# A change to a kernel

A Trainium2 kernel in raw Bass for eight cores. Each change is traced through the code before it is run; then its result is given, and at the end why.

## The inputs

From the reference program:

~~~python
D_MODEL = 1024
BATCH = 8
SEQ = 2048
DEPTH = 1
DEC_BATCH = 128
DEC_SEQ = 8
D_MIX = D_MODEL
D_SSD = D_MIX // 2
SSD_HEAD_DIM = 64
N_SSD_HEADS = D_SSD // SSD_HEAD_DIM
SSD_STATE = 128
SSD_GROUPS = 2
CONV_W = 4
CONV_DIM = D_SSD + 2 * SSD_GROUPS * SSD_STATE
SSD_CHUNK = 64
D_GLA = D_MIX - D_SSD
N_GLA_HEADS = 4
GLA_DV = D_GLA // N_GLA_HEADS
GLA_DK = GLA_DV // 2
GLA_RANK = 16
GLA_GATE_NORMALIZER = 16.0
GLA_CHUNK = 64
D_FF = 2816
EPS = 1e-6
SSD_SPLITS = (D_SSD, CONV_DIM, N_SSD_HEADS)
GLA_SPLITS = (N_GLA_HEADS * GLA_DK, N_GLA_HEADS * GLA_DK, D_GLA, D_GLA, GLA_RANK)
IN_COLS = sum(SSD_SPLITS) + sum(GLA_SPLITS)
def setup_inputs(seed: int = 0) -> dict:
    key = jax.random.key(seed)
    ks = jax.random.split(key, 32)
    nrm = jax.random.normal
    f32 = jnp.float32
    x_prompt = nrm(ks[0], (BATCH, SEQ, D_MODEL), f32)
    x_sample = nrm(ks[1], (DEC_BATCH, DEC_SEQ, D_MODEL), f32)
    state_ssd = 0.3 * nrm(ks[2], (DEPTH, DEC_BATCH, N_SSD_HEADS, SSD_HEAD_DIM, SSD_STATE), f32)
    state_conv = nrm(ks[3], (DEPTH, DEC_BATCH, CONV_W - 1, CONV_DIM), f32)
    state_gla = 0.3 * nrm(ks[4], (DEPTH, DEC_BATCH, N_GLA_HEADS, GLA_DK, GLA_DV), f32)
    g_ffn1 = 1.0 + 0.05 * nrm(ks[5], (DEPTH, D_MODEL), f32)
    w_ffn1_in = nrm(ks[6], (DEPTH, D_MODEL, 2 * D_FF), f32) * D_MODEL ** -0.5
    w_ffn1_out = nrm(ks[7], (DEPTH, D_FF, D_MODEL), f32) * D_FF ** -0.5
    g_mix = 1.0 + 0.05 * nrm(ks[8], (DEPTH, D_MODEL), f32)
    w_in = nrm(ks[9], (DEPTH, D_MODEL, IN_COLS), f32) * D_MODEL ** -0.5
    conv_w = nrm(ks[10], (DEPTH, CONV_W, CONV_DIM), f32) * CONV_W ** -0.5
    conv_b = 0.02 * nrm(ks[11], (DEPTH, CONV_DIM), f32)
    dt0 = jnp.exp(jax.random.uniform(ks[12], (DEPTH, N_SSD_HEADS), f32, np.log(1e-3), np.log(1e-1)))
    dt_bias = dt0 + jnp.log(-jnp.expm1(-dt0))
    a_log = jnp.log(jax.random.uniform(ks[13], (DEPTH, N_SSD_HEADS), f32, 1.0, 16.0))
    d_skip = 1.0 + 0.1 * nrm(ks[14], (DEPTH, N_SSD_HEADS), f32)
    g_ssd_norm = 1.0 + 0.05 * nrm(ks[15], (DEPTH, D_SSD), f32)
    w_gk2 = nrm(ks[16], (DEPTH, GLA_RANK, N_GLA_HEADS * GLA_DK), f32) * GLA_RANK ** -0.5
    b_gk = 0.1 * nrm(ks[17], (DEPTH, N_GLA_HEADS * GLA_DK), f32)
    g_gla_norm = 1.0 + 0.05 * nrm(ks[18], (DEPTH, GLA_DV), f32)
    w_out = nrm(ks[19], (DEPTH, D_MIX, D_MODEL), f32) * D_MIX ** -0.5
    g_ffn2 = 1.0 + 0.05 * nrm(ks[20], (DEPTH, D_MODEL), f32)
    w_ffn2_in = nrm(ks[21], (DEPTH, D_MODEL, 2 * D_FF), f32) * D_MODEL ** -0.5
    w_ffn2_out = nrm(ks[22], (DEPTH, D_FF, D_MODEL), f32) * D_FF ** -0.5
    g_final = 1.0 + 0.05 * nrm(ks[23], (D_MODEL,), f32)
    return {'x_prompt': x_prompt, 'x_sample': x_sample, 'state_ssd': state_ssd,
            'state_conv': state_conv, 'state_gla': state_gla, 'g_ffn1': g_ffn1,
            'w_ffn1_in': w_ffn1_in, 'w_ffn1_out': w_ffn1_out, 'g_mix': g_mix, 'w_in': w_in,
            'conv_w': conv_w, 'conv_b': conv_b, 'dt_bias': dt_bias, 'a_log': a_log,
            'd_skip': d_skip, 'g_ssd_norm': g_ssd_norm, 'w_gk2': w_gk2, 'b_gk': b_gk,
            'g_gla_norm': g_gla_norm, 'w_out': w_out, 'g_ffn2': g_ffn2,
            'w_ffn2_in': w_ffn2_in, 'w_ffn2_out': w_ffn2_out, 'g_final': g_final}
~~~

## The kernel

This version passes the check below. Parts that the changes do not touch are left out, as marked.

~~~python
import numpy as np
import concourse.bass as bass
import concourse.mybir as mybir
from contextlib import ExitStack
from concourse.bass_utils import run_bass_kernel_spmd
F32 = mybir.dt.float32
BF16 = mybir.dt.bfloat16
AF = mybir.ActivationFunctionType
ALU = mybir.AluOpType
NCORES = 8
D = 1024
KC = 8
# ... lines 13 to 17 left out
NT = NCH * 128
# ... lines 19 to 25 left out
PV_G1, PV_GM, PV_G2, PV_GF = 0, 8, 16, 24
# ... lines 27 to 34 left out
NPV = 738
# ... lines 36 to 58 left out
def make_pvec(inp):
    pv = np.zeros((128, NPV), np.float32)
# ... lines 61 to 123 left out
        self.e, self.sem, self.seen = e, sem, {}
    def wait_ge(self, name, value):
        if value > self.seen.get(name, 0):
            self.seen[name] = value
            self.e.wait_ge(self.sem[name], value)
NR = 6
# ... lines 130 to 136 stand in the diff
BASE = [0, 1152]
CHUNKS = [list(range(0, 9)), list(range(9, 17))]
def tile_chunks(h, ti):
    t0, n = TILES[h][ti]
    return list(range(t0 // 128, (t0 + n) // 128))
# ... lines 142 to 149 left out
def norm(j, h, ti):
    return [("NS", j, h, ti), ("N1", j, h, ti)] + [("N2", j, h, ti, kc) for kc in range(8)]
def ahead(units, nrm, gap):
    if not nrm:
        return units
    return nrm[:1] + units[:gap - 1] + weave(units[gap - 1:], nrm[1:])
# ... lines 156 to 162 stand in the diff
    nt = NTILE[h]
    out, m0 = [], 0
    for g, G in enumerate(GROUPS):
# ... lines 166 to 184 left out
def proj_units(h, norms, nxt):
    nt = NTILE[h]
    out = []
    for ti in range(nt):
        v = [("TM", h, "v", c) for c in tile_chunks(h, ti)]
        q = [("QK", h, b, ti) for b in range(2)]
        part = [("GD", h, ti)] + v[:2] + [("GK", h, ti, 0), ("GK", h, ti, 1)] + v[2:]
# ... lines 192 to 198 stand in the diff
    xb = [(cc, ti) for cc in range(8) for ti in range(nt)]
    zg = [("TM", h, w, c) for w in "zg" for c in CHUNKS[h]]
    late = [u for u in zg if nxt and u[3] >= 4]
    other = [("QK", h, b, ti) for b in (2, 3) for ti in range(nt)] + [u for u in zg if u not in late]
    done = 0
    n = len(xb)
    for k in range(n + 3):
        if k == 0:
            out.append(("XH", h) + xb[0])
        if k < n:
            out += [("XB", h) + xb[k], ("XT", h) + xb[k] + (0,)]
        if 2 <= k < n + 2:
            out.append(("XT", h) + xb[k - 2] + (2,))
        if 1 <= k < n + 1:
            out.append(("XT", h) + xb[k - 1] + (1,))
        if k + 1 < n and xb[k + 1][1] == 0:
# ... lines 215 to 224 stand in the diff
        if k >= n:
            out += late[:1]
# ... lines 227 to 235 stand in the diff
    s.append([("SQb", 15), ("LDv", 1)])
    s.append([("y0", 0), ("LDxc", 1)])
    s.append([("tz", 0), ("o4a", 0), ("LDz", 1)])
    s.append([("ssq", 0), ("o4b", 0)])
    s.append([("mty", 0), ("mtg", 0), ("LDg", 1)])
    s.append([("mix", 0), ("zero", 1)])
    return s
# ... lines 243 to 253 stand in the diff
        cs = chunk_slots(p, ps[i + 1] if i + 1 < len(ps) else None)
        for k, steps in enumerate(cs):
            at = start + i * offset + k
            while len(slots) <= at:
                slots.append([])
            slots[at] = slots[at] + steps
# ... lines 260 to 273 left out
def merge(units, slots):
# ... lines 275 to 282 left out
    for s in slots[k:]:
        out += s
    return out
SPACING, SOON = 9000, 16
def make_order():
    nA, nB = NTILE
# ... lines 289 to 295 stand in the diff
    k = pu.index(("XH", 1, 0, 0))
    o += merge(u + pu[:k], rec_slots(0, 8)) + pu[k:]
    o += [("LD" + w, CHUNKS[1][0]) for w in ("a", "qkb", "xc", "z", "v", "g")]
    o += wo_units(0, lambda ti: norm(2, 0, ti))
    u = ffn_units(1, 0, lambda ti: norm(2, 0, nA - 1) if ti == 0 else [], none)
# ... lines 301 to 305 left out
    for ti in range(nA):
# ... lines 307 to 327 left out
class Plan:
    def __init__(self, order):
        self.order, self.at = [], {}
        self.bank_rel = []
        self.slots, self.slot_rel = [], []
        self.xready, self.xn, self.xfree, self.gready, self.gfree = {}, {}, {}, {}, {}
# ... lines 334 to 340 stand in the diff
        slot_of, first_use, last_use = {}, {}, {}
        self.kinds = {}
        xread = [0] * 9
        gread = 0
        rread = ("dv", 0)
        y1pe = 0
        hdv = {}
        def take(i, kind, ring, until):
            b = ring[turn[kind] % len(ring)]
            turn[kind] += 1
            if b in (0, 1, 2) and u[0] not in ("Y2",) and u[1] == 1 and b not in self.states:
                self.states[b] = last[b]
                last[b] = None
                i["states"] = i.get("states", []) + [b]
            i.setdefault(kind, []).append((b, last.get(b)))
            if kind == "ob":
                self.stores[b] += 1
                if u[0] in ("QK", "GA", "XF", "TM", "AT"):
                    self.kinds[(u[1], "a" if u[0] == "AT" else "qkb" if u[0] in ("QK", "GA") else "xc" if u[0] == "XF" else u[2])] = list(self.stores)
                until = ("ob%s" % b, 16 * self.stores[b])
            last[b] = until
# ... lines 362 to 369 left out
        for u in order:
# ... lines 371 to 390 left out
            elif k == "N2":
                j, h, ti, kc = u[1:]
                i["rs"] = self.at[("N1", j, h, ti)]["ac"] + 2
                i["sq"] = self.at[("N1", j, h, ti)]["pe"] + 1
                i["xfree"] = max(xread[b] for b in cols_of(h, ti))
                c["dv"] += 1
                rread = ("dv", c["dv"])
                self.xn.setdefault((j, h, ti), []).append(c["dv"])
# ... lines 399 to 407 stand in the diff
                i["gfree"] = gread
                base = f * FSLOTS
                src = base + m + 4 * g
# ... lines 411 to 445 left out
                ti = u[3] if k in ("XB", "QK") else u[2] if k == "GD" else [t for t in range(NTILE[h]) if u[3] in tile_chunks(h, t)][0]
# ... lines 447 to 520 left out
            elif k == "DE":
                i["du"] = self.dt_ready[CHUNKS[u[1]][0]]
                self.bank_rel.append(("ac", c["ac"] + (5 if u[1] == 0 else 4)))
                c["pe"] += 1
                c["ac"] += 5 if u[1] == 0 else 4
                for ch in CHUNKS[u[1]]:
# ... lines 527 to 538 stand in the diff
                self.slot_rel[s] = c["pe"]
                last_use[s] = u
                first_use.setdefault(s, u)
        self.order = spread(self.order, self.slots, first_use, last_use)
        self.total = c
def build():
    nc = bass.Bass("TRN2", target_bir_lowering=False)
    P = Plan(make_order())
# ... lines 547 to 573 left out
    with es:
        def sb(name, cols, dt=F32):
            return es.enter_context(nc.sbuf_tensor("b_" + name, [128, cols], dt))[:]
        def v3(ap, a):
            return ap.rearrange("p (a b) -> p a b", a=a)
        xT = v3(sb("x", 8 * NT), 8)
# ... lines 580 to 586 left out
        pv = sb("pv", NPV)
# ... lines 588 to 603 left out
        rstd = sb("rstd", 512)
        buf = [sb("buf%d" % i, 512) for i in range(NOB)]
        xg = gTroom[:, 0:4608].bitcast(F32).rearrange("p (j t) -> p j t", j=2)
        gd = gTroom[:, 4608:6912].bitcast(F32)
# ... lines 608 to 610 left out
        xc = v3(sb("xc", 1024, BF16), 8)
        qkb = sb("qkb", 768).rearrange("p (w b t) -> p w b t", w=3, b=2)
        zs = sb("zs", 512)
        gs = sb("gs", 512)
        vt = sb("vt", 512, BF16)
        dtT = v3(sb("dtT", NCH * 8), NCH)
        E3 = v3(sb("E3", NCH * 24), NCH)
# ... lines 618 to 624 stand in the diff
        decv = v3(dec, 8)
        xs = sb("xs", 512, BF16)
        Bt = sb("Bt", 256, BF16)
# ... lines 628 to 648 left out
        S = [carve(512, F32), carve(512, F32), ST] + buf[0:2]
# ... lines 650 to 669 left out
        sem = {n: es.enter_context(nc.semaphore("s_" + n)) for n in names}
# ... lines 671 to 674 left out
        def xtile(h, ti):
            t0, n = TILES[h][ti]
            return t0, n, slice(t0, t0 + n), slice(t0 - BASE[h], t0 - BASE[h] + n)
        def rowpos(h, ti):
            t0 = TILES[h][ti][0]
# ... lines 680 to 689 left out
        with nc.Block() as block:
            @block.tensor
            def _(e):
                at = Waiter(e, sem)
                def mm(out, lhsT, rhs, start=True, stop=True):
                    return e.matmul(out, lhsT=lhsT, rhs=rhs, start=start, stop=stop)
# ... lines 696 to 708 left out
                def N1(i, j, h, ti):
                    t0, n, gsl, xsl = xtile(h, ti)
                    at.wait_ge("onesb", 1)
                    sums(i, (lambda kc: sqm[:, kc, 0:n]) if (j, h) == (0, 1) else (lambda kc: X[:, kc, xsl]), n)
                def Y1(i, h, ti):
                    n = xtile(h, ti)[1]
                    sums(i, lambda kc: sqm[:, kc, 0:n], n)
                def FA(i, f, h, g, m, ti):
                    t0, n, gsl, xsl = xtile(h, ti)
# ... lines 718 to 724 left out
                def FB(i, f, h, g, dc, ti):
                    t0, n, gsl, xsl = xtile(h, ti)
# ... lines 727 to 734 left out
                def fm(i, h, blk, ti, rows, w, step, c0):
                    t0, n, gsl, xsl = xtile(h, ti)
# ... lines 737 to 741 left out
                def GD(i, h, ti):
                    fm(i, h, 0, ti, 40, weights(i["slot"]), 40, 0)
                def XB(i, h, cc, ti):
                    fm(i, h, cc, ti, 128, weights(i["slot"]), 128, (cc % 2) * 1024)
                def QK(i, h, blk, ti):
                    fm(i, h, blk, ti, 128, weights(i["slot"]), 128, (blk % 2) * 1024)
                def GK(i, h, ti, j):
                    t0, n, gsl, xsl = xtile(h, ti)
                    at.wait_ge("wgk", 16)
                    at.wait_ge("ac", i["gd"])
                    mm(bank(i["pe"])[:, 0:n], wgk2[0:16, j * 128:j * 128 + 128], gd[0:16, xsl]).then_inc(sem["pe"], 1)
                def DT(i, h):
                    b = bank(i["pe"])
                    at.wait_ge("ac", i["gd"])
# ... lines 756 to 759 left out
                def DE(i, h):
                    cs = CHUNKS[h]
                    n = len(cs)
                    b = bank(i["pe"])
                    at.wait_ge("dv", i["du"])
                    for k, m in enumerate((TRI, UU, OO)):
# ... lines 766 to 774 stand in the diff
                def AT(i, h, c):
                    b = bank(i["pe"])
                    at.wait_ge("dv", i["du"])
                    for k, ch_ in enumerate(CHUNKS[h][c:c + 4]):
                        x = mm(b[0:8, 128 * k:128 * k + 128], dtA[:, c + k, :], TRI[min(ch_, 1)])
                    x.then_inc(sem["pe"], 1)
                def TM(i, h, w, c):
# ... lines 782 to 789 left out
                def WO(i, h, dc, ti):
                    t0, n, gsl, xsl = xtile(h, ti)
# ... lines 792 to 794 left out
                    at.wait_ge("mix", cs[-1] + 1)
                    c0 = cs[0] - CHUNKS[h][0]
                    for kc in range(8):
# ... lines 798 to 804 stand in the diff
                        x = mm(Rk[2][:, 128 + 128 * g:256 + 128 * g], xc[:, 4 + g, :], xc[:, 6 + g, :])
                    x.then_inc(sem["gtm"], 1)
                def xst(p):
                    at.wait_ge("t1", 2 * p)
                    at.wait_ge("SGn", 2 * (p - 1))
                    for cc in range(6):
                        x = e.transpose(R3b[:, cc * 128:cc * 128 + 128], xc[:, cc, :], identb)
                    x.then_inc(sem["xsm"], 1)
                def yin(p, b):
# ... lines 814 to 833 left out
                def att(p):
# ... lines 835 to 845 left out
                def om(p):
# ... lines 847 to 854 left out
                    x.then_inc(sem["om"], 1)
# ... lines 856 to 861 left out
                def mix(p):
# ... lines 863 to 870 left out
                def om0(p):
# ... lines 872 to 875 left out
                def SQb(q):
# ... lines 877 to 897 left out
                    for h in range(4):
                        x = mm(Rk[2][64 * (h % 2):64 * (h % 2) + 64, (h // 2) * 128:(h // 2) * 128 + 128],
                               km[i][:, h * 64:h * 64 + 64], vt[:, h * 128:h * 128 + 128])
                    x.then_inc(sem["sgu"], 1)
                def y0(p):
# ... lines 903 to 909 stand in the diff
                    elif u[0] in rec:
                        rec[u[0]](*u[1:])
            @block.scalar
            def _(e):
                at = Waiter(e, sem)
                def act(out, in_, func, **kw):
                    return e.activation(out=out, in_=in_, func=func, **kw)
                def squares(i, h, ti, dst):
                    t0, n, gsl, xsl = xtile(h, ti)
                    for kc in range(8):
                        at.wait_ge("xk%d" % kc if (h, ti) == (0, 0) else xsem[(h, min(ti, NTILE[h] - 1))], 16)
                        at.wait_ge("dv", i["xr"][kc])
                        act(dst(kc), xT[:, kc, gsl], AF.Square).then_inc(sem["ac"], 1)
                def NS(i, j, h, ti):
                    t0, n, gsl, xsl = xtile(h, ti)
# ... lines 925 to 927 left out
                    else:
                        at.wait_ge("pe", i["xfree"])
                        squares(i, h, ti, lambda kc: X[:, kc, xsl])
                def YS(i, h, ti):
                    n = xtile(h, ti)[1]
# ... lines 933 to 938 stand in the diff
                    at.wait_ge(*i["rstd"])
                    at.wait_ge("init", 1)
                    act(rstd[:, 0:n], Dk[i["pe"] % 4][:, 0:n], AF.Ln, bias=epst, scale=1.0 / D).then_inc(sem["ac"], 1)
                    at.wait_ge("ac", i["ac"] + 1)
                    act(rstd[:, 0:n], rstd[:, 0:n], AF.Exp, scale=-0.5).then_inc(sem["ac"], 1)
                def N1(i, j, h, ti):
                    rsqrt(i, h, ti)
                def Y1(i, h, ti):
                    rsqrt(i, h, ti)
                def free(i, kind, k=0):
                    b, until = i[kind][k]
                    if b in i.get("states", []):
                        last_stores(at, b)
                    if until:
                        at.wait_ge(*until)
                    return buf[b]
                def FA(i, f, h, g, m, ti):
# ... lines 956 to 958 left out
                    act(t[:, 0:n], Dk[i["pe"] % 4][:, 0:n], AF.Tanh, scale=0.5).then_inc(sem["ac"], 1)
                def GD(i, h, ti):
                    t0, n, gsl, xsl = xtile(h, ti)
                    at.wait_ge("pe", i["pe"] + 1)
                    e.copy(out=gd[0:40, xsl], in_=Dk[i["pe"] % 4][0:40, 0:n]).then_inc(sem["ac"], 1)
                def GA(i, h, ti):
                    t0, n, gsl, xsl = xtile(h, ti)
                    ls = []
                    for j in range(2):
                        ls.append(free(i, "th", j)[:, 0:n])
                        at.wait_ge("dv", i["xg"][j])
                        act(ls[j], xg[:, j, xsl], AF.Abs).then_inc(sem["ac"], 1)
                    for j in range(2):
                        at.wait_ge("ac", i["ac"] + 1 + j)
                        act(ls[j], ls[j], AF.Exp, scale=-1.0).then_inc(sem["ac"], 1)
                    for j in range(2):
                        at.wait_ge("ac", i["ac"] + 3 + j)
                        act(ls[j], ls[j], AF.Ln, bias=1.0).then_inc(sem["ac"], 1)
                def AX(i):
                    al = pv[:, PV_ALOG:PV_ALOG + 8]
                    at.wait_ge("pvec", 16)
                    act(al, al, AF.Exp).then_inc(sem["ac"], 1)
                def DU(i, h):
# ... lines 982 to 984 left out
                    act(d, dtT[:, cs[0]:cs[-1] + 1, :], AF.Abs).then_inc(sem["ac"], 1)
                    at.wait_ge("ac", i["ac"] + 1)
                    act(d, d, AF.Exp, scale=-1.0).then_inc(sem["ac"], 1)
                    at.wait_ge("ac", i["ac"] + 2)
                    act(d, d, AF.Ln, bias=1.0).then_inc(sem["ac"], 1)
                def DE(i, h):
# ... lines 991 to 994 left out
                    for k in range(3):
                        act(E3[:, cs[0]:cs[-1] + 1, 8 * k:8 * k + 8], v3(b[:, 72 * k:72 * k + 8 * n], n), AF.Exp).then_inc(sem["ac"], 1)
                    act(nac[:, cs[0]:cs[-1] + 1, :], v3(b[:, 0:8 * n], n), AF.Copy, scale=-1.0).then_inc(sem["ac"], 1)
                    if h == 0:
                        act(decS, b[:, 256:384], AF.Exp).then_inc(sem["ac"], 1)
                def AT(i, h, c):
                    n = 128 * len(CHUNKS[h][c:c + 4])
                    o = free(i, "ob")
                    at.wait_ge("pe", i["pe"] + 1)
                    e.copy(out=o[0:8, 0:n], in_=Dk[i["pe"] % 4][0:8, 0:n]).then_inc(sem["ac"], 1)
# ... lines 1005 to 1011 stand in the diff
                    w = pv[:, PV_CW + 24 + cc:PV_CW + 25 + cc]
                    cb = pv[:, PV_CB + cc:PV_CB + cc + 1]
# ... lines 1014 to 1016 left out
                        e.copy(out=rowS[cc % 2][:, :, 3:11], in_=b[:, 0:128].rearrange("p (s t) -> p s t", s=16)).then_inc(sem["ac"], 1)
                    e.copy(out=row[cc % 2][:, o + 3:o + 3 + n - s], in_=b[:, s:n]).then_inc(sem["ac"], 1)
                    if s:
                        act(a[:, 0:128], b[:, 0:128], AF.Identity, scale=w, bias=cb).then_inc(sem["ac"], 1)
                    act(a[:, s:n], b[:, s:n], AF.Identity, scale=w, bias=cb).then_inc(sem["ac"], 1)
                def XF(i, h, cc, ti):
# ... lines 1023 to 1025 left out
                    act(o[:, 0:n], buf[i["pa"][0][0]][:, 0:n], AF.Silu).then_inc(sem["ac"], 1)
                def QK(i, h, blk, ti):
# ... lines 1028 to 1030 left out
                    act(o[:, 0:n], Dk[i["pe"] % 4][:, 0:n], AF.Copy, scale=0.125 if blk < 2 else 1.0).then_inc(sem["ac"], 1)
                def TM(i, h, w, c):
# ... lines 1033 to 1036 left out
                        e.copy(out=o.bitcast(BF16)[:, 0:512], in_=b).then_inc(sem["ac"], 1)
                    else:
                        act(o, b, AF.Silu).then_inc(sem["ac"], 1)
                def gq1(p):
# ... lines 1041 to 1047 left out
                    if p == 0:
                        at.wait_ge("pe", N1F["pe"] + 1)
                        at.wait_ge("outs", 16)
                        act(eq, b, AF.Exp, scale=1.0 / 16.0).then_inc(sem["eq"], 1)
                        act(ek, b, AF.Exp, scale=-1.0 / 16.0).then_inc(sem["ek"], 1)
                        act(decG, b.rearrange("p b (s t) -> p b s t", t=8)[:, :, :, 7], AF.Exp, scale=1.0 / 16.0).then_inc(sem["decG"], 1)
                    else:
                        at.wait_ge("bp", p)
                        act(eq, ek, AF.Exp, scale=1.0 / 16.0).then_inc(sem["eq"], 1)
                        act(ek, ek, AF.Exp, scale=-1.0 / 16.0).then_inc(sem["ek"], 1)
                        act(sm, b.rearrange("p b (s t) -> p b s t", t=64)[:, :, :, 63], AF.Exp, scale=1.0 / 16.0).then_inc(sem["sm"], 1)
                def seg(p):
                    at.wait_ge("yi", p)
                    at.wait_ge("R", p + 1)
                    at.wait_ge("ac", P.dec_ready[p])
                    for h in range(8):
                        x = act(decv[:, h, :], bca[:, h * 128:h * 128 + 128], AF.Exp, bias=nac[:, p, h:h + 1])
                        if h % 4 == 3:
                            x.then_inc(sem["decT"], 1)
                def xst(p):
# ... lines 1068 to 1079 left out
                def att(p):
# ... lines 1081 to 1085 left out
                def o4a(p):
# ... lines 1087 to 1090 left out
                    at.wait_ge("om", p)
# ... lines 1092 to 1103 left out
                def mix(p):
# ... lines 1105 to 1112 left out
                    e.copy(out=mixed[:, c, :, :].rearrange("p k t -> p (k t)"), in_=R2b[:, 0:1024]).then_inc(sem["mix"], 1)
                def SQa(q):
                    i = q % 2
                    at.wait_ge("pe", N1F["pe"] + 1)
                    at.wait_ge("lsS%d" % (q % NSB), 16 * (q // NSB + 1))
                    at.wait_ge("syx", q - 1)
                    e.copy(out=Sb[i], in_=S[q % NSB]).then_inc(sem["sbc"], 1)
# ... lines 1120 to 1126 stand in the diff
                        dense[u[0]](P.at[u], *u[1:])
                    elif u[0] in rec:
                        rec[u[0]](*u[1:])
            @block.vector
            def _(e):
                at = Waiter(e, sem)
                def tt(out, a, b, op):
                    return e.tensor_tensor(out=out, in0=a, in1=b, op=op)
# ... lines 1135 to 1140 left out
                def free(i, kind, k=0):
                    b, until = i[kind][k]
                    if b in i.get("states", []):
                        last_stores(at, b)
                    if until:
                        at.wait_ge(*until)
                    return buf[b]
                def N2(i, j, h, ti, kc):
                    t0, n, gsl, xsl = xtile(h, ti)
                    g = (PV_G1, PV_GM, PV_G2)[j] + kc
                    at.wait_ge("pvg", 16)
                    at.wait_ge("pe", max(i["sq"], i["xfree"]))
                    at.wait_ge("ac", i["rs"])
# ... lines 1154 to 1159 stand in the diff
                def FA(i, f, h, g, m, ti):
                    t0, n, gsl, xsl = xtile(h, ti)
                    s = free(i, "sc")[:, 0:n]
                    at.wait_ge("ac", i["ac"] + 1)
                    stt(s, buf[i["th"][0][0]][:, 0:n], 1.0, Dk[i["pe"] % 4][:, 0:n], ALU.add, ALU.mult).then_inc(sem["dv"], 1)
                    at.wait_ge("dv", i["dv"] + 1)
                    at.wait_ge("pe", max(i["pe"] + 2, i["gfree"]))
                    tt(gT[:, m - sum(GROUPS[:g]), xsl], s, Dk[(i["pe"] + 1) % 4][:, 0:n], ALU.mult).then_inc(sem["dv"], 1)
                def FB(i, f, h, g, dc, ti):
                    t0, n, gsl, xsl = xtile(h, ti)
                    at.wait_ge("dv", i["x"])
                    at.wait_ge("pe", i["pe"] + 1)
                    stt(xT[:, dc, gsl], Dk[i["pe"] % 4][:, 0:n], 0.25, xT[:, dc, gsl], ALU.mult, ALU.add).then_inc(sem["dv"], 1)
                def WO(i, h, dc, ti):
                    t0, n, gsl, xsl = xtile(h, ti)
                    at.wait_ge("dv", i["x"])
                    at.wait_ge("pe", i["pe"] + 1)
                    tt(xT[:, dc, gsl], Dk[i["pe"] % 4][:, 0:n], xT[:, dc, gsl], ALU.add).then_inc(sem["dv"], 1)
                def GK(i, h, ti, j):
                    t0, n, gsl, xsl = xtile(h, ti)
                    at.wait_ge("pe", i["pe"] + 1)
                    ts1(xg[:, j, xsl], Dk[i["pe"] % 4][:, 0:n], pv[:, PV_BGK + j:PV_BGK + j + 1], ALU.add).then_inc(sem["dv"], 1)
                def GA(i, h, ti):
                    t0, n, gsl, xsl = xtile(h, ti)
                    d = i["dv"]
                    nc_ = len(tile_chunks(h, ti))
                    for j in range(2):
                        at.wait_ge("ac", i["ac"] + 5 + j)
                        s = xg[:, j, xsl]
                        stt(s, s, 0.0, buf[i["th"][j][0]][:, 0:n], ALU.min, ALU.subtract).then_inc(sem["dv"], 1)
                    for j in range(2):
                        o = free(i, "ob", j)
                        at.wait_ge("dv", d + 1 + j)
                        for k, ch_ in enumerate(tile_chunks(h, ti)):
                            w = slice(k * 128, k * 128 + 128)
                            m = cst[:, C_SCAN:C_SCAN + 128] if ch_ == 0 else ones_f
                            e.tensor_tensor_scan(o[:, w], m, xg[:, j, xsl][:, w], 0.0, ALU.mult, ALU.add).then_inc(sem["dv"], 1)
                def DT(i, h):
                    cs = CHUNKS[h]
                    at.wait_ge("pe", i["pe"] + 1)
                    tt(dtT[:, cs[0]:cs[-1] + 1, :], v3(Dk[i["pe"] % 4][:, 0:8 * len(cs)], len(cs)),
                       bc(pv[:, PV_DTB:PV_DTB + 8].unsqueeze(1), [128, len(cs), 8]), ALU.add).then_inc(sem["dv"], 1)
                def DU(i, h):
# ... lines 1203 to 1206 left out
                    stt(x, x, 0.0, dts[:, 0:n, :], ALU.max, ALU.add).then_inc(sem["dv"], 1)
                    at.wait_ge("dv", i["dv"] + 1)
                    tt(y, x, bc(pv[:, PV_ALOG:PV_ALOG + 8].unsqueeze(1), [128, n, 8]), ALU.mult).then_inc(sem["dv"], 1)
# ... lines 1210 to 1212 left out
                           bc(SEQ.unsqueeze(2), [128, 16, 8]), ALU.mult).then_inc(sem["dv"], 1)
                def AX(i):
# ... lines 1215 to 1218 left out
                    ts1(al, al, -1.0, ALU.mult).then_inc(sem["dv"], 1)
# ... lines 1220 to 1223 left out
                    e.tensor_copy(out=r[:, o:o + 3], in_=hist[:, cc, :]).then_inc(sem["dv"], 1)
                    if h == 0:
                        at.wait_ge("conv", 16)
                        e.tensor_copy(out=rowS[cc % 2][:, :, 0:3], in_=ch[:, cc, :].rearrange("p (s t) -> p s t", t=3)).then_inc(sem["dv"], 1)
                def XT(i, h, cc, ti, t):
                    n = xtile(h, ti)[1]
                    r, a = row[cc % 2], buf[i["pa"][0][0]]
                    rs = rowS[cc % 2]
# ... lines 1232 to 1238 left out
                        stt(aS, rs[:, :, t:t + 8], w, aS, ALU.mult, ALU.add).then_inc(sem["dv"], 1)
                    stt(a[:, s:n], r[:, o + t:o + t + n - s], w, a[:, s:n], ALU.mult, ALU.add).then_inc(sem["dv"], 1)
                    if t == 0 and two:
                        e.tensor_copy(out=ch[:, cc, :].rearrange("p (s t) -> p s t", t=3), in_=rs[:, :, 8:11]).then_inc(sem["dv"], 1)
                    if t == 0 and ti == NTILE[h] - 1:
                        e.tensor_copy(out=hist[:, cc, :], in_=r[:, o + n - s:o + n - s + 3]).then_inc(sem["dv"], 1)
                def gq2(p):
# ... lines 1246 to 1254 left out
                def scm(p):
# ... lines 1256 to 1260 left out
                def xd(p):
# ... lines 1262 to 1284 left out
                def y0(p):
                    at.wait_ge("syx", 16)
                    ysum(0, Rk[3][:, 0:512])
                def att(p):
# ... lines 1289 to 1291 left out
                def om(p):
# ... lines 1293 to 1311 left out
                def mtg(p):
# ... lines 1313 to 1315 left out
                    for h in range(4):
                        c = slice(h * 128, h * 128 + 128)
                        stt(mtok[:, 512 + h * 128:640 + h * 128], b[:, c], rs4[:, h:h + 1], gs[:, c], ALU.mult, ALU.mult).then_inc(sem["mtg"], 1)
                def SQa(q):
# ... lines 1320 to 1323 left out
                    ts1(Bm[i], Bt, SEQ[:, q:q + 1], ALU.mult).then_inc(sem["bm"], 1)
                    at.wait_ge("ktc", 1)
                    at.wait_ge("sgu", q - 1)
                    ts1(km[i], ktT, SEQ[:, q:q + 1], ALU.mult).then_inc(sem["km"], 1)
                def SQb(q):
# ... lines 1329 to 1331 left out
                    tt(s, s, Rk[3][:, 0:512], ALU.add).then_inc(sem["sadd"], 1)
# ... lines 1333 to 1335 left out
                    tt(g, g, Rk[2][:, 0:256].rearrange("p (b v) -> p b v", b=2), ALU.add).then_inc(sem["gadd"], 1)
                    at.wait_ge("gadd", q + 1)
                    at.wait_ge("decG", 1)
                    tt(g, g, bc(decG[:, :, q:q + 1], [128, 2, 128]), ALU.mult).then_inc(sem["gmul"], 1)
# ... lines 1340 to 1342 left out
                dense = dict(N2=N2, Y2=Y2, FA=FA, FB=FB, WO=WO, GK=GK, GA=GA, AX=AX, DT=DT, DU=DU, XH=XH, XT=XT)
                rec = dict(gq2=gq2, scm=scm, xd=xd, y=y, y0=y0, att=att, om=om, ssq=ssq, o4b=o4b, mty=mty, mtg=mtg, SQa=SQa, SQb=SQb)
# ... lines 1345 to 1350 left out
            def _(e):
                at = Waiter(e, sem)
                def tt(out, a, b, op):
                    return e.tensor_tensor(out=out, in0=a, in1=b, op=op)
                def WL(s):
                    src, cols = P.slots[s]
                    if s >= NR:
                        at.wait_ge("pe", P.slot_rel[s - NR])
                    elif s == 0:
                        at.wait_ge("xk5", 16)
# ... lines 1361 to 1366 stand in the diff
                        at.wait_ge("ac", i["ac"] + 1)
                        tt(o.rearrange("p (h v) -> p h v", h=4), o.rearrange("p (h v) -> p h v", h=4),
                           bc(ggla.unsqueeze(1), [128, 4, 128]), ALU.mult).then_inc(sem["pl"], 1)
                def R(p):
# ... lines 1371 to 1373 left out
                    tt(b, b, bc(NEG[min(p, 1)].unsqueeze(1), [128, 8, 128]), ALU.add).then_inc(sem["R"], 1)
                def gq1(p):
                    if p > 0:
# ... lines 1377 to 1379 left out
                        tt(ek, b, bc(b[:, :, 63:64], [128, 2, 128]), ALU.subtract).then_inc(sem["bp"], 1)
                def gq2(p):
                    at.wait_ge("attm", p)
                    at.wait_ge("ek", p + 1)
                    tt(kt, qkb[:, 1, :, :], ek, ALU.mult).then_inc(sem["kt"], 1)
# ... lines 1385 to 1387 left out
                def xd(p):
                    at.wait_ge("tz", 2 * p - 1)
                    at.wait_ge("xsb", 2 * p + 1)
                    tt(hs(t2), hs(xs), bc(dsk.unsqueeze(2), [128, 8, 64]), ALU.mult).then_inc(sem["t2"], 1)
                    if p > 0:
                        at.wait_ge("ac", P.dec_ready[p])
# ... lines 1394 to 1396 left out
                        tt(hs(ST), hs(ST), bc(E3[:, p, 16:24].unsqueeze(2), [128, 8, 64]), ALU.mult).then_inc(sem["dST"], 1)
                def att(p):
                    if p > 0:
                        at.wait_ge("sm", p)
                        at.wait_ge("SGn", 2 * (p - 1))
                        at.wait_ge("om", p - 1)
                        at.wait_ge("zero", 3)
                        tt(SGb, SG, bc(sm[:, :, 0:1], [128, 2, 128]), ALU.mult).then_inc(sem["SGb"], 1)
                        tt(SG, SG, bc(sm[:, :, 1:2], [128, 2, 128]), ALU.mult).then_inc(sem["dSG"], 1)
                def tz(p):
                    at.wait_ge("t1", 2 * p + 2)
                    at.wait_ge("t2", p + 1)
                    tt(t1, t1, t2, ALU.add).then_inc(sem["tz"], 1)
                    at.wait_ge("tz", 2 * p + 1)
                    at.wait_ge("ldz", 16 * (p + 1))
                    tt(t1, t1, zs, ALU.mult).then_inc(sem["tz"], 1)
                def ssq(p):
                    at.wait_ge("ms2", p + 1)
                    at.wait_ge("mty", 2 * p)
                    tt(rs2[:, 0:2], ss2[:, 2:4], bc(nhalf, [128, 2]), ALU.pow).then_inc(sem["rs2"], 1)
                def o4b(p):
                    at.wait_ge("ms4", p + 1)
                    at.wait_ge("mtg", 4 * p)
                    tt(rs4, ms4, bc(nhalf, [128, 4]), ALU.pow).then_inc(sem["rs4"], 1)
                def SQa(q):
# ... lines 1422 to 1430 left out
                    e.tensor_copy(out=Cm[i][:, :, o], in_=xc[:, 6:8, o]).then_inc(sem["cm"], 1)
# ... lines 1432 to 1436 left out
                    at.wait_ge("ac", P.dec_ready[0])
                    tt(hs(s), hs(s), bc(decS.rearrange("p (q h) -> p q h", q=16)[:, q, :].unsqueeze(2), [128, 8, 64]), ALU.mult).then_inc(sem["sdec"], 1)
                def zero(p):
                    for b in "SG":
                        at.wait_ge("os%s2" % b, 16 * len(range(2, 16, NSB)))
                    e.memset(ST, 0.0).then_inc(sem["zero"], 1)
# ... lines 1443 to 1449 stand in the diff
                        dense[u[0]](P.at[u], *u[1:])
                    elif u[0] in rec:
                        rec[u[0]](*u[1:])
            @block.sync
            def _(e):
                at = Waiter(e, sem)
                def out(i, dst, src, k=0):
# ... lines 1457 to 1463 stand in the diff
                    k = len(tile_chunks(h, ti))
                    for j in range(2):
                        at.wait_ge("dv", i["dv"] + 2 + (j + 1) * k)
                        out(i, qkb_t[:, 2, j, t0:t0 + n], buf[i["ob"][j][0]][:, 0:n], j)
                def QK(i, h, blk, ti):
                    t0, n, gsl, xsl = xtile(h, ti)
                    at.wait_ge("ac", i["ac"] + 1)
                    out(i, qkb_t[:, blk // 2, blk % 2, t0:t0 + n], buf[i["ob"][0][0]][:, 0:n])
                def XF(i, h, cc, ti):
                    t0, n, gsl, xsl = xtile(h, ti)
                    at.wait_ge("ac", i["ac"] + 1)
                    out(i, xc_t[:, cc, t0:t0 + n], buf[i["ob"][0][0]].bitcast(BF16)[:, 0:n])
                def TM(i, h, w, c):
# ... lines 1477 to 1483 left out
                    else:
                        at.wait_ge("pl", i["pl"] + 1)
                        out(i, zg_t[c, :, 1, :], o)
                def stored(p, w):
                    for b, n in enumerate(P.kinds[(0 if p < CHUNKS[1][0] else 1, w)]):
                        at.wait_ge("ob%d" % b, 16 * n)
                def AT(i, h, c):
# ... lines 1491 to 1494 left out
                def LDa(p):
# ... lines 1496 to 1498 left out
                def LDxc(p):
# ... lines 1500 to 1507 left out
                    e.dma_start(out=xc, in_=xc_t[:, :, p * 128:p * 128 + 128]).then_inc(sem["ldxc"], 16)
                def LDqkb(p):
# ... lines 1510 to 1515 left out
                def LDv(p):
# ... lines 1517 to 1521 left out
                def LDz(p):
# ... lines 1523 to 1525 left out
                def LDg(p):
# ... lines 1527 to 1529 left out
                def LS(q):
                    k = q % NSB
                    at.wait_ge("pe", N1F["pe"] + 1)
                    if q in (3, 4):
                        for b in (q - 3, 2):
                            at.wait_ge(*P.states[b])
# ... lines 1536 to 1539 left out
                def SQb(q):
# ... lines 1541 to 1552 left out
                def om(p):
# ... lines 1554 to 1564 left out
                for kc in range(8):
                    e.dma_start(out=xT[:, kc, 0:384], in_=xv[:, kc, 0:384]).then_inc(sem["xk%d" % kc], 16)
                    if kc == 3:
# ... lines 1568 to 1578 stand in the diff
                dense = dict(Y2=Y2, GA=GA, AT=AT, QK=QK, XF=XF, TM=TM, XT=XT)
                rec = dict(LDa=LDa, LDxc=LDxc, LDqkb=LDqkb, LDv=LDv, LDz=LDz, LDg=LDg, LS=LS, SQa=SQa, SQb=SQb, y=y, om=om)
                for u in P.order:
                    if u[0] in dense:
                        dense[u[0]](P.at[u], *u[1:])
                    elif u[0] in rec:
                        rec[u[0]](*u[1:])
                for b in range(NOB):
                    at.wait_ge("ob%d" % b, 16 * P.stores[b])
# ... lines 1588 to 1592 left out
def prep_core_inputs(inp, core):
    xp = np.asarray(inp["x_prompt"][core], np.float32)
    xs = np.asarray(inp["x_sample"][16 * core:16 * core + 16], np.float32).reshape(128, D)
# ... lines 1596 to 1642 left out
    return tuple(np.ascontiguousarray(p, dtype=np.float32) for p in parts)
# ... lines 1644 to 1646 left out
~~~

## The check

Each version is built for the chip and then run in the instruction-level simulator with its race detector on. The run must end, and the outputs must be finite and agree with the reference within bounds. A version can fail by a data race, a semaphore race, a deadlock, NaN or inf, wrong values, a read of memory that it has not written, or a refusal by the build. The simulator fills memory that was never written with NaN and refuses most reads of bytes that still belong to an earlier tile.

## Change 1, to the kernel above

~~~diff
--- before.py
+++ after.py
@@ -130,7 +130,7 @@
 NPA = 4
 NSB = 5
 NOB = 8
-OB_GATES, OB_XBC, OB_END = (0, 1, 2, 3, 6, 7), (0, 1, 2, 3, 4, 5), (0, 1, 2, 3)
+OB_GATES, OB_XBC, OB_END, OB_LAST = (0, 1, 2, 3, 6, 7), (0, 1, 2, 3, 4, 5), (0, 1, 2, 3), tuple(range(8))
 TH, SC, PA = (4, 5), (6, 7), (6, 7, 8, 9)
 TILES = [[(0, 384), (384, 384), (768, 384)], [(1152, 512), (1664, 512), (1664, 256), (1920, 256)]]
 NTILE = [3, 2]
@@ -156,7 +156,7 @@
 def tile_by_tile(of_tile, last, tiles):
     out = of_tile(tiles[0])
     for before, ti in zip(tiles, tiles[1:]):
-        out += ahead(of_tile(ti), last(before), 4)
+        out += ahead(of_tile(ti), last(before), 2)
     return out
 HEAD = [3, 4]
 def ffn_units(f, h, norms, last, end=None):
@@ -192,7 +192,7 @@
         if ti > 0:
             part.insert(2, ("GA", h, ti - 1))
         if ti == nt - 1:
-            part += [("DT", h), q[0], ("GA", h, ti), ("DU", h)] + nxt[:1] + [q[1], ("DE", h)] + [("AT", h, c) for c in range(0, len(CHUNKS[h]), 4)] + nxt[1:2]
+            part += [("DT", h), q[0], ("GA", h, ti), ("DU", h)] + nxt[:1] + [q[1]] + nxt[1:2]
         else:
             part += q
         out += ahead(part, norms(ti), 3)
@@ -215,10 +215,12 @@
             out.append(("XH", h) + xb[k + 1])
         if k >= 3:
             out.append(("XF", h) + xb[k - 3])
+        if k == 1:
+            out.append(("DE", h))
+        if k in (2, 3, 4) and 4 * (k - 2) < len(CHUNKS[h]):
+            out.append(("AT", h, 4 * (k - 2)))
         if k == n // 2:
             out += nxt[10:11]
-        if k == n and nxt:
-            out += [("LDa", 0), ("LDqkb", 0), ("LDv", 0)]
         upto = len(other) * min(k + 1, n) // n
         out += other[done:upto]
         done = upto
@@ -227,9 +229,10 @@
             late = late[1:]
     if not nxt:
         return out
-    return out + [("LDxc", 0)] + nxt[2:10] + late[:2] + nxt[11:] + [("LS", q) for q in range(3)] + late[2:] + [("LDz", 0), ("LDg", 0)]
+    loads = [("LD" + w, 0) for w in ("a", "qkb", "xc", "v", "z", "g")] + [("LS", q) for q in range(3)]
+    return out + nxt[2:10] + late[:2] + nxt[11:] + late[2:] + loads
 def sample_slots():
-    s = [[("R", 0), ("gq1", 0)], [("seg", 0), ("gq2", 0)], [("xs", 0), ("scm", 0), ("LDqkb", 1), ("LDa", 1)], [("xd", 0)],
+    s = [[("R", 0), ("gq1", 0)], [("seg", 0), ("gq2", 0)], [("xs", 0), ("gt", 0), ("scm", 0), ("LDqkb", 1), ("LDa", 1)], [("xd", 0)],
          [("att", 0), ("om0", 0)], [("SQa", 0)]]
     for q in range(1, 16):
         s.append([("SQa", q), ("SQb", q - 1)])
@@ -243,11 +246,11 @@
 def chunk_slots(p, nxt):
     def ld(w):
         return [("LD" + w, nxt)] if nxt is not None else []
-    return [[("R", p), ("gq1", p)], [("seg", p), ("gq2", p)], [("xs", p), ("scm", p)] + ld("qkb") + ld("a"), [("xd", p)],
+    return [[("R", p), ("gq1", p)], [("seg", p), ("gq2", p)], [("xs", p), ("gt", p), ("scm", p)] + ld("qkb") + ld("a"), [("xd", p)],
             [("y", p)], [("att", p), ("tz", p)] + ld("xc"), [("om", p), ("ssq", p), ("o4a", p)] + ld("z"),
             [("mty", p), ("o4b", p)] + ld("v"), [("mtg", p)] + ld("g"), [("mix", p)]]
 def rec_slots(h, offset):
-    slots = [[]] + (sample_slots() if h == 0 else [])
+    slots = [[], [], [], []] + sample_slots() if h == 0 else [[]]
     ps = [p for p in CHUNKS[h] if p > 0]
     start = len(slots)
     for i, p in enumerate(ps):
@@ -289,7 +292,7 @@
     none = lambda ti: []
     o = norm(0, 0, 0)
     o += ffn_units(0, 0, lambda ti: norm(0, 0, ti + 1) if ti + 1 < nA else [], lambda ti: norm(1, 0, ti))
-    o.insert(o.index(("N1", 0, 0, nA - 1)) + 1, ("AX",))
+    o.insert(o.index(("N1", 1, 0, 0)) + 1, ("AX",))
     o += proj_units(0, lambda ti: norm(1, 0, nA - 1) if ti == 0 else [], norm(0, 1, 0) + norm(0, 1, 1)[:2])
     u = ffn_units(0, 1, lambda ti: norm(0, 1, 1)[2:] if ti == 0 else [], lambda ti: norm(1, 1, ti))
     pu = proj_units(1, lambda ti: norm(1, 1, 1) if ti == 0 else [], [])
@@ -334,7 +337,7 @@
         self.dt_ready, self.dec_ready = {}, {}
         c = dict(pe=0, ac=0, dv=0, pl=0)
         turn = dict(ob=0, th=0, sc=0, pa=0)
-        self.row_rel, self.room, self.roompe = {}, {}, {}
+        self.row_rel, self.room = {}, {}
         self.states = {}
         last = {}
         self.stores = [0] * NOB
@@ -399,9 +402,15 @@
             elif k == "Y2":
                 h, ti, kc = u[1:]
                 i["rs"] = self.at[("Y1", h, ti)]["ac"] + 2
-                c["dv"] += 1
-                take(i, "ob", OB_END, None)
-                rread = ("dv", c["dv"])
+                i["x"] = self.xready[(h, ti, kc)]
+                take(i, "ob", OB_END if ti < 2 else OB_LAST, None)
+                i["pool"] = (h, ti) == (1, 0) or (ti == 3 and kc in (1, 4, 7))
+                if i["pool"]:
+                    c["pl"] += 1
+                    c["ac"] += 1
+                else:
+                    c["dv"] += 1
+                rread = ("pl", c["pl"]) if i["pool"] else ("dv", c["dv"])
             elif k == "FA":
                 f, h, g, m, ti = u[1:]
                 i["xn"] = self.xn[(0 if f == 0 else 2, h, ti)]
@@ -527,12 +536,10 @@
                     self.dec_ready[ch] = c["ac"]
             elif k == "AT":
                 i["du"] = self.dt_ready[CHUNKS[u[1]][0]]
-                take(i, "ob", OB_GATES, None)
+                take(i, "ob", OB_XBC, None)
                 self.bank_rel.append(("ac", c["ac"] + 1))
                 c["pe"] += 1
                 c["ac"] += 1
-                self.room[u[1]] = max(self.room[u[1]], i["du"])
-                self.roompe[u[1]] = c["pe"]
             for s in use:
                 while len(self.slot_rel) <= s:
                     self.slot_rel.append(0)
@@ -618,7 +625,8 @@
         nac = v3(sb("nac", NCH * 8), NCH)
         bca = sb("bca", 1024)
         dts = v3(gd[:, 0:72], 9)
-        dtA = v3(gd[:, 72:144], 9)
+        dtAf = sb("dtA", 72)
+        dtA = v3(dtAf, 9)
         t12 = sb("t12", 1024)
         t1, t2 = t12[:, 0:512], t12[:, 512:1024]
         dec = sb("dec", 1024, BF16)
@@ -766,9 +774,9 @@
                         o = b[:, 72 * k:72 * k + 8 * n]
                         if h == 0:
                             mm(o[:, 0:8], m[0], dtA[:, 0, :])
-                            x = mm(o[:, 8:], m[1], gd[:, 80:72 + 8 * n])
+                            x = mm(o[:, 8:], m[1], dtAf[:, 8:8 * n])
                         else:
-                            x = mm(o, m[1], gd[:, 72:72 + 8 * n])
+                            x = mm(o, m[1], dtAf[:, 0:8 * n])
                     if h == 0:
                         x = mm(b[:, 256:384], ones_f, rhq)
                     x.then_inc(sem["pe"], 1)
@@ -798,7 +806,7 @@
                         c = (dc % 2) * 1024 + kc * 128
                         x = mm(b[:, 0:n].rearrange("p (c t) -> p c t", t=128), w[:, c:c + 128], mixed[:, c0:c0 + len(cs), kc, :], kc == 0, kc == 7)
                     x.then_inc(sem["pe"], 1)
-                def seg(p):
+                def gt(p):
                     at.wait_ge("mix", p)
                     at.wait_ge("ldxc", 16 * (p + 1))
                     for g in range(2):
@@ -903,7 +911,7 @@
                     at.wait_ge("sadd", 16)
                     yin(0, Rk[3])
                 dense = dict(N1=N1, Y1=Y1, FA=FA, FB=FB, GD=GD, XB=XB, QK=QK, GK=GK, DT=DT, DE=DE, AT=AT, TM=TM, WO=WO)
-                rec = dict(seg=seg, xs=xst, y=y, att=att, om=om, mix=mix, om0=om0, SQb=SQb, y0=y0)
+                rec = dict(gt=gt, xs=xst, y=y, att=att, om=om, mix=mix, om0=om0, SQb=SQb, y0=y0)
                 for u in P.order:
                     if u[0] in dense:
                         dense[u[0]](P.at[u], *u[1:])
@@ -933,6 +941,12 @@
                     at.wait_ge("pe", WOE[1])
                     at.wait_ge("pe", i["y1"])
                     squares(i, h, ti, lambda kc: sqm[:, kc, 0:n])
+                def Y2(i, h, ti, kc):
+                    n = xtile(h, ti)[1]
+                    if i["pool"]:
+                        o = buf[i["ob"][0][0]][:, 0:n]
+                        at.wait_ge("pl", i["pl"] + 1)
+                        act(o, o, AF.Copy, scale=pv[:, PV_GF + kc:PV_GF + kc + 1]).then_inc(sem["ac"], 1)
                 def rsqrt(i, h, ti):
                     n = xtile(h, ti)[1]
                     at.wait_ge("pe", i["pe"] + 1)
@@ -1005,7 +1019,6 @@
                 def XB(i, h, cc, ti):
                     t0, n, gsl, xsl = xtile(h, ti)
                     b = Dk[i["pe"] % 4]
-                    at.wait_ge("pe", P.roompe[h])
                     at.wait_ge(*i["row"])
                     a = free(i, "pa")
                     at.wait_ge("pe", i["pe"] + 1)
@@ -1120,7 +1133,7 @@
                     at.wait_ge("lsG%d" % (q % NSB), 16 * (q // NSB + 1))
                     at.wait_ge("som", q - 1)
                     e.copy(out=Gb[i], in_=G[q % NSB]).then_inc(sem["gbc"], 1)
-                dense = dict(NS=NS, YS=YS, N1=N1, Y1=Y1, FA=FA, GD=GD, GA=GA, AX=AX, DU=DU, DE=DE, AT=AT, XB=XB, XF=XF, QK=QK, TM=TM)
+                dense = dict(NS=NS, YS=YS, N1=N1, Y1=Y1, Y2=Y2, FA=FA, GD=GD, GA=GA, AX=AX, DU=DU, DE=DE, AT=AT, XB=XB, XF=XF, QK=QK, TM=TM)
                 rec = dict(gq1=gq1, seg=seg, xs=xst, y=y, att=att, o4a=o4a, ssq=ssq, mix=mix, SQa=SQa)
                 for u in P.order:
                     if u[0] in dense:
@@ -1154,6 +1167,8 @@
                     stt(X[:, kc, xsl], xT[:, kc, gsl], pv[:, g:g + 1], rstd[:, 0:n], ALU.mult, ALU.mult).then_inc(sem["dv"], 1)
                 def Y2(i, h, ti, kc):
                     t0, n, gsl, xsl = xtile(h, ti)
+                    if i["pool"]:
+                        return
                     o = free(i, "ob")
                     at.wait_ge("ac", i["rs"])
                     stt(o[:, 0:n], xT[:, kc, gsl], pv[:, PV_GF + kc:PV_GF + kc + 1], rstd[:, 0:n], ALU.mult, ALU.mult).then_inc(sem["dv"], 1)
@@ -1361,6 +1376,15 @@
                     elif s == 4:
                         at.wait_ge("x1", 16)
                     e.dma_start(out=slotv(s)[:, 0:cols], in_=wst_d[src, :, 0:cols]).then_inc(sem["w%d" % (s % NR)], 16)
+                def Y2(i, h, ti, kc):
+                    t0, n, gsl, xsl = xtile(h, ti)
+                    if i["pool"]:
+                        b, until = i["ob"][0]
+                        if until:
+                            at.wait_ge(*until)
+                        at.wait_ge("ac", i["rs"])
+                        at.wait_ge("dv", i["x"])
+                        tt(buf[b][:, 0:n], xT[:, kc, gsl], rstd[:, 0:n], ALU.mult).then_inc(sem["pl"], 1)
                 def TM(i, h, w, c):
                     if w == "g":
                         o = buf[i["ob"][0][0]]
@@ -1443,7 +1467,7 @@
                     e.memset(STb, 0.0).then_inc(sem["zero"], 1)
                     e.memset(SG, 0.0).then_inc(sem["zero"], 1)
                 e.memset(qz, 0.0).then_inc(sem["qz0"], 1)
-                dense = dict(TM=TM)
+                dense = dict(TM=TM, Y2=Y2)
                 rec = dict(WL=WL, R=R, gq1=gq1, gq2=gq2, xd=xd, att=att, tz=tz, ssq=ssq, o4b=o4b, SQa=SQa, zero=zero)
                 for u in P.order:
                     if u[0] in dense:
@@ -1457,7 +1481,10 @@
                     e.dma_start(out=dst, in_=src).then_inc(sem["ob%d" % i["ob"][k][0]], 16)
                 def Y2(i, h, ti, kc):
                     t0, n, gsl, xsl = xtile(h, ti)
-                    at.wait_ge("dv", i["dv"] + 1)
+                    if i["pool"]:
+                        at.wait_ge("ac", i["ac"] + 1)
+                    else:
+                        at.wait_ge("dv", i["dv"] + 1)
                     out(i, yT_d[kc * 128:kc * 128 + 128, t0:t0 + n], buf[i["ob"][0][0]][:, 0:n])
                 def GA(i, h, ti):
                     t0, n, gsl, xsl = xtile(h, ti)
@@ -1568,11 +1595,11 @@
                         e.dma_start(out=pv[:, 0:PV_CW], in_=pvec_d[:, 0:PV_CW]).then_inc(sem["pvg"], 16)
                 for (h, ti), n in xsem.items():
                     if (h, ti) == (1, 0):
+                        at.wait_ge("w5", 16)
                         e.dma_start(out=pv[:, PV_CW:], in_=pvec_d[:, PV_CW:]).then_inc(sem["pvec"], 16)
                         e.dma_start(out=cst, in_=consts_d).then_inc(sem["consts"], 16)
                         e.dma_start(out=wgk2[0:16, :], in_=wgk2_d).then_inc(sem["wgk"], 16)
                         e.dma_start(out=ch, in_=sconv_d.rearrange("p (k s) -> p k s", k=8)).then_inc(sem["conv"], 16)
-                        at.wait_ge("w5", 16)
                     if (h, ti) != (0, 0):
                         c = xtile(h, ti)[2]
                         e.dma_start(out=xT[:, :, c], in_=xv[:, :, c]).then_inc(sem[n], 16)
~~~

### Trace

1. Hunks in order.
- Constants: `OB_LAST = tuple(range(8))`, an output ring over buf 0 to 7.
- `tile_by_tile`: gap 4 becomes 2.
- `proj_units`: `DE` and `AT` leave the last tile part. `DE` goes to trip k == 1 of the XB loop, `AT` to trips 2, 3, 4. All first loads (`LDa` ... `LDg`, `LS` 0 to 2) move to the end.
- `sample_slots`, `chunk_slots`: new step `("gt", p)` between `("xs", p)` and `("scm", p)`.
- `rec_slots`: four empty slots in front when h == 0.
- `make_order`: `AX` goes after `N1(1,0,0)`.
- Plan: `roompe` removed. `Y2` gains `pool`, counters `pl` and `ac`. `AT` takes from `OB_XBC` and no longer raises `room`.
- Build: `dtA` gets its own 72-column fp32 buffer (288 bytes per partition). `DE` reads `dtAf`.
- PE: `seg` becomes `gt` (bank `Rk[2]`, semaphore `gtm`).
- ACT: `Y2` scales in place; `XB` loses the `roompe` wait.
- DVE: `Y2` skips pool units. Pool: new `Y2` product. Sync: `Y2` waits `ac` or `dv`, and the `w5` wait moves before the `pvec` load.

2. `OB_LAST` and the rings. `take` sets `b = ring[turn[kind] % len(ring)]` and stores `last.get(b)` as the wait, so a buffer that changes ring still carries its last release. Buf 4 to 7 were `TH`, `SC` and `PA` buffers, all recorded in the same `last`. The `states` branch excludes `Y2`. Closed by `i.setdefault(kind, []).append((b, last.get(b)))`.

3. `dtA` move. With h = 0, n = 9: `o[:, 8:]` has 64 columns and `dtAf[:, 8:72]` has 64. With h = 1, n = 8: `dtAf[:, 0:64]` matches 64. Does `DU(1)` overwrite `dtA` while `DE(0)` or `AT(0)` still reads it? DVE `DT(1)` waits `at.wait_ge("pe", i["pe"] + 1)` for a matmul issued after them on PE. The Trainium skill's TensorE page says matmuls start and complete in program order, so that count covers the earlier reads. `DU(1)` follows `DT(1)` on DVE. Closed.

4. Removed `roompe` wait. It protected PE reads of the old `gd[:, 72:144]` from the row writes. Those reads now go to `dtAf`. The remaining PE reads of `gd` are `GK` and `DT`, whose results DVE consumes before `DU`. Removing `max(self.room, i["du"])` leaves a question about `dts`, which DVE's `DU` still reads in `gd[:, 0:72]`. The lines that set `room`, `i["row"]` and the carve of `row` are left out, so this stays undecided.

5. `DE` and `AT` later. `dec_ready` is set from the new `ac` count, and both `seg` and `xd` wait it. `self.kinds[(h, "a")]` is snapshotted at the last `AT`. For h = 0, n is 24, the `AT` trips are 2, 3, 4 (c = 0, 4, 8), and `LDa` now follows the whole loop. For h = 1, n is 16 and c is 0 and 4. Sync issues in plan order, so each store precedes the load that waits for it. No cycle.

6. Pool `Y2`. Operands are `buf`, `xT` and `rstd`, all SBUF, so GpSimd may access them. The chain is `ac` rs and `dv` x, then the product increments `pl`. ACT waits `pl` at `i["pl"] + 1` and scales in place, and sync waits `ac` at `i["ac"] + 1`. Reuse waits for the store through `until`. At tile (1,0), all eight units are pool, and `rread` becomes `("pl", ...)`, which `rsqrt` awaits. At ti == 3 the mixed readers end with kc = 7 on Pool, and `TILES[1]` ends at index 3, so no later listed tile of that half rewrites `rstd`. Counts agree between Plan and the engines.

7. `w5` earlier on sync. The load of slot 5 follows slot 4, which waits `x1`. `x1` is an input-tile load; its place in `xsem` is in left-out lines. If it precedes (1,0), sync issued it before blocking. The old code also blocked on `w5` before the (1,0) tile load, so no new cycle appears among tile loads. `AX` waits `pvec` and now sits later.

8. The `gt` step. The old `seg` on PE had `at.wait_ge("mix", p)` and `at.wait_ge("ldxc", 16 * (p + 1))`, then multiplied `xc[:, 4 + g, :]` by `xc[:, 6 + g, :]`. The old slot order was `seg` in slot 1 and `xs` in slot 2, so that wait on PE also stood in front of `xst`. The new slot 2 reads `[("xs", p), ("gt", p), ("scm", p)]`; `xs` now comes first.
   What does `xst` wait for on PE? Its printed lines are complete: `at.wait_ge("t1", 2 * p)`, `at.wait_ge("SGn", 2 * (p - 1))`, then six `e.transpose(R3b[...], xc[:, cc, :], identb)`. There is no `ldxc` wait.

9. First trip, p = 0. The waits are t1 >= 0 and SGn >= -2; `Waiter` skips both because they do not exceed `seen` 0. The writer is `e.dma_start(out=xc, in_=xc_t[...]).then_inc(sem["ldxc"], 16)`, issued by sync. Can another engine hand the order to PE? Slots 0 and 1 hold `R`, `gq1`, `seg` and `gq2`. ACT `seg` waits `yi`, `R` and `ac`. Pool `gq2` waits `attm` and `ek` and reads `qkb`. Nothing printed there consumes `xc`; part of DVE `gq2` is left out, but it sits in a step that forms gate products, and PE would still need a wait on it. The dense PE units merged in wait on `ac`, `dv` and weights, not on `ldxc`.
   The four empty slots and the intervening FFN units may give the load time to land. Elapsed time is not an order: the DMA page says the ordering an author has is the full completion count of the semaphore.

10. Middle trip, p = 5. `LDxc(5)` is issued in slot 5 of chunk 4. `xs(5)` waits t1 >= 10 and SGn >= 8, both produced by chunk 4's work. The last `ldxc` value PE has waited for through `gt(4)` is 16 * 5 = 80, which covers chunks 0 to 4. Chunk 5 needs 96, and that wait now comes only in `gt(5)`, after the six transposes. At p = 16 the same holds: 272 is awaited only after the read.

11. Remaining points on `gt`. `mix` >= p is met because `mix(p-1)` lands in slot 1 of p with offset 8, which is the first half's offset. `scm` follows `gt`, so no deadlock. The first-slot expression parses as `([...] + sample_slots()) if h == 0 else [[]]`, as needed. ACT keeps its own `seg`, and PE drops `seg` from `rec`, so it is simply skipped there.

12. Weighing. The `dts` question is open and rests on lines left out. The `xc` fault is on printed lines and recurs for every chunk: PE transposes read `xc` with no order after the DMA that fills it, because the covering `ldxc` wait moved behind them. Under a race detector this is an unordered DMA write and PE read of one SBUF buffer. The forecast is a data race on `xc`, first met at `xs(0)`.

Verdict before the run: it fails with a data race (chance of passing: 6 in 100).

### Result

The version failed with a data race.

~~~text
RaceCondition: Single-core race (core 0)
READ(b_xc) without proper synchronization with prior op WRITE(b_xc) that updates s_ldxc to 16, but this READ only waited on s_ldxc >= 0. The prior op is SDMA packets on HWDGE queue of SP (qSPDynamicHW) engines 0,1,2,3,4,5,6,7,8,9,10,11,12,13,14,15 (#92 on engine 0).
Prior Instruction I-16690 :  SP DMACopy out=[dt.bfloat16@b_xc_set:[[1024, 128], [128, 8], [1, 128]]] in=[dt.bfloat16@xc_t_set:[[2176, 1024], [1, 1], [1, 128]]] queue=qSPDynamicHW mode=Copy oob_is_err=True cce_op=AluOpType.bypass single_packet=False ant_dge_precooked=False  update:S[s_ldxc]+=16
Current Instruction I-2811 :  PE Matmult out=[dt.bfloat16@pr3_set:[[1024, 128], [1, 128]]] in=[dt.bfloat16@b_identb_set:[[128, 128], [1, 128]], dt.bfloat16@b_xc_set:[[1024, 128], [1, 128]]] start_tensor_calc=True stop_tensor_calc=True is_transpose=True tile_size=(128, 128) tile_position=(0, 0) 
~~~

## Trying a fix

Steps 9 and 10 of the trace found this fault. The message matches the first trip: I-16690 is `LDxc(0)`, raising `s_ldxc` to 16, and I-2811 is a transpose in PE's `xst(0)`, whose queue has waited for 0. The repair needs `ldxc` at `16 * (p + 1)` before `xst` reads.

~~~diff
--- before.py
+++ after.py
@@ -816,4 +816,5 @@
                     at.wait_ge("t1", 2 * p)
                     at.wait_ge("SGn", 2 * (p - 1))
+                    at.wait_ge("ldxc", 16 * (p + 1))
                     for cc in range(6):
                         x = e.transpose(R3b[:, cc * 128:cc * 128 + 128], xc[:, cc, :], identb)
~~~

PE now waits for 16 at p = 0 and 96 at p = 5 before the transposes, and `gt` keeps its `mix` wait for `Rk[2]`. Each `LDxc` stands earlier in the plan than its `xs`, so a deadlock is unlikely, and no space is added. The remaining risk is a fault that this race hid, chiefly the smaller `room` bound over `dts` or the moved loads; the first row writes likely follow `XH`, which comes after `DU` on DVE. Chance of passing: 82 in 100.

The patched version passed the check.

The run confirms that the `ldxc` wait ahead of the six transposes clears the reported race and that no further fault shows in the simulator; the patched version was not run on a chip. The patch cures the fault: `gt` stays behind `xs`, and only the transposes' unordered lead over the load is given up. The try's `XH` point was a guess at left-out lines. The pass does not prove each hunk alone.

## Why change 1 failed

The deciding rule comes from the Trainium skill's DMA page: only the full completion increment shows that the data has landed. Before the change, PE `seg` in slot 1 held that wait for `ldxc`, and the queue's order carried it to `xst` in slot 2. A chip could transpose stale bytes of `xc`, since nothing but elapsed time keeps the load ahead.

The trace in hindsight. Steps 8 and 9 decided it, and they hold on the point that matters. Step 9's "wait on `ac`, `dv` and weights" is incomplete: printed `N1` also waits `onesb`, which leaves the finding intact. Step 11's "`mix(p-1)` lands in slot 1 of p" fails for p = 1: `mix(0)` is in the last sample slot, before chunk 1 starts; the wait is still met. It fails for p = 9 too: `CHUNKS[1]` starts there with its own `rec_slots` list, so `mix(8)` stands at the end of the first half's slots; and for p = 10 to 16 that list has offset 9, so `mix(p-1)` lands in slot 0 of p; those waits are also met. The other counts hold: 10, 8, 80, 96 and 272. The failing run stopped at chunk 0, so step 10's later chunks rest on the code. Steps 4 and 7 rested on left-out lines (`room`, the carve of `row`, the place of `x1`). The patched version keeps those changes and passed, so the checker found no fault there; the chip is not settled by that.

To carry over. When a step holding a semaphore wait is moved or split on one engine, list the other steps of that engine that touch the buffer which the wait guards. Check that each is still ordered after the DMA or the other engine's work, by its own wait, by an earlier wait on its queue, or through a wait on work that itself follows the awaited count.
